# A change to a kernel

A Trainium2 kernel in Tile. Each change is traced through the code before it is run; then its result is given, and at the end why.

## The inputs

From the reference program:

~~~python
D_MODEL = 1024
BATCH = 1
SEQ = 512
DEPTH = 1
MEM_LEN = 256
D_MIX = D_MODEL
HEAD_DIM = 64
SG_WIDTH = D_MIX // 2
SG_GROUPS = SG_WIDTH // HEAD_DIM
SG_CHUNK = 128
NSA_WIDTH = D_MIX - SG_WIDTH
NSA_HEADS = NSA_WIDTH // HEAD_DIM
NSA_KV_HEADS = 2
NSA_GROUP = NSA_HEADS // NSA_KV_HEADS
KV_WIDTH = NSA_KV_HEADS * HEAD_DIM
N_BRANCH = 3
CMP_BLOCK = 32
CMP_STRIDE = 16
CMP_HIDDEN = 256
SLC_BLOCK = 64
SLC_TOPK = 16
WINDOW = 512
Q_BLOCK = 128
FORCE_SCORE = 1e4
IN_COLS = 2 * SG_WIDTH + NSA_WIDTH + 6 * KV_WIDTH + NSA_HEADS * N_BRANCH
MEM_HEADS = 4
MEM_HEAD_DIM = 128
D_FF = 4 * D_MODEL
EPS = 1e-6
DEPTH_2 = 2
GRID_W = 64
CTX_LEN = 256
D_FF_2 = ((8 * D_MODEL // 3 + 255) // 256) * 256
HALF_STEP = 0.5
N_MOD = 9
RMS_EPS = 1e-6
NEG_INF = -1e30
CONV_CH = D_MODEL // 4
CONV_K = 3
POOL_CH = D_MODEL // 4
POOL_WINDOWS = (2, 4, 8, 16)
POOL_GROUP = POOL_CH // 4
NA_HEAD_DIM = 64
NA_CH = D_MODEL // 2
NA_HEADS = NA_CH // NA_HEAD_DIM
NA_KH_MAX = 8
NA_KW = 16
NA_QC = 16
def setup_inputs(seed=0):
    out = dict(first_inputs(seed))
    for name, value in second_inputs(seed + 1).items():
        if name != "x":
            out[name + "_2"] = value
    return out
def setup_inputs(seed=0):
    import zlib
    import numpy as np
    out = dict(_drawn_inputs(seed))
    spreads = {}
    factors = {'sg_ln_g': 3.793,
     'sg_ln_b': 8.0,
     'q_norm_g': 5.044,
     'k_norm_g': 4.7,
     'cmp_b1': 4.897,
     'cmp_b2': 2.968,
     'norm_mem_g': 8.0,
     'mem_kv_norm_g': 8.0,
     'mem_q_norm_g': 8.0,
     'mem_k_norm_g': 8.0,
     'ctx_2': 4.169,
     'b_mod_2': 6.71,
     'norm_g_2': 8.0,
     'pool_scale_2': 26.133,
     'rpb_2': 64.0,
     'final_g_2': 8.18}
    for name, (base, spread) in spreads.items():
        noise = np.random.default_rng([zlib.crc32(name.encode()), seed]).standard_normal(out[name].shape)
        drawn = base * np.exp(spread * noise) if base else spread * noise
        out[name] = __import__('jax').numpy.asarray(drawn.astype(out[name].dtype))
    for name, factor in factors.items():
        out[name] = (out[name] * factor).astype(out[name].dtype)
    return out
~~~

## The kernel

This version passes the check below. Parts that the changes do not touch are left out, as marked.

~~~python
from contextlib import ExitStack
import numpy as np
import concourse.bass as bass
import concourse.tile as tile
from concourse import mybir
F32 = mybir.dt.float32
F32R = mybir.dt.float32r
BF16 = mybir.dt.bfloat16
I32 = mybir.dt.int32
AF = mybir.ActivationFunctionType
OP = mybir.AluOpType
AX = mybir.AxisListType.X
T = 512
TC = 256
EPS = 1e-6
NEG = -1e30
# ... lines 17 to 23 left out
class Pack:
    def __init__(self):
        self.arrays = {}
        self.parts = {}
        self.size = {}
        self.pieces = {}
    def add(self, flat, keyed):
        for key, a in keyed:
            p, nk, nc = a.shape
            pos = self.size.get(flat, 0)
            self.pieces[key] = (flat, pos, nk, nc)
            self.parts.setdefault(flat, []).append(np.ascontiguousarray(a).reshape(-1))
            self.size[flat] = pos + a.size
    def done(self):
        for flat, parts in self.parts.items():
            self.arrays[flat] = np.concatenate(parts)
        self.parts = {}
def fm(w, key):
# ... lines 42 to 53 stand in the diff
    for g, n in enumerate(groups):
        a = w[k0 * 128:(k0 + n) * 128].reshape(n, 128, 4, 256).transpose(2, 1, 0, 3)
        out += [((key, g, m), a[m]) for m in range(4)]
        k0 += n
    return out
def cols(v):
    v = np.asarray(v).reshape(-1)
    return v.reshape(-1, 128).T
def constants():
    p = np.arange(128)
    ident = np.eye(128, dtype=np.float32)
    tri = np.where(p[None, :] > p[:, None], np.float32(NEG), np.float32(0))
    t = np.arange(T)
    n = np.arange(31)
    cmp = np.where(n[None, :] * 16 + 31 <= t[:, None], np.float32(0), np.float32(NEG))
    cmp = cmp.reshape(4, 128, 31).transpose(1, 0, 2).reshape(128, 124)
    diag = np.kron(np.eye(2, dtype=np.float32), np.full((64, 64), 1 / 64, np.float32))
    half = np.kron(np.eye(2, dtype=np.float32), np.ones((64, 1), np.float32))
    ones = np.ones((128, 1), np.float32)
    inv = np.stack([np.repeat([1 / WINDOWS[2 * i], 1 / WINDOWS[2 * i + 1]], 64) for i in range(2)], 1)
    edge = np.ones((128, 2, 16), np.float32)
# ... lines 75 to 81 left out
    parts = dict(tri=tri, diag=diag, ident=ident, cmp=cmp, half=half, ones=ones, inv=inv,
                 edge=edge.reshape(128, 32))
    at, off = {}, 0
    for k, a in parts.items():
        at[k] = (off, a.shape[1])
        off += a.shape[1]
    return at, np.concatenate([a.astype(np.float32) for a in parts.values()], axis=1)
def lay_out(i):
    pk = Pack()
    a = pk.arrays
    a["xT"] = i["x"][0].T.reshape(8, 128, T).transpose(1, 0, 2)
    a["memT"] = i["mem"][0].T.reshape(8, 128, TC).transpose(1, 0, 2)
    a["ctxT"] = i["ctx_2"][0].T.reshape(8, 128, TC).transpose(1, 0, 2)
    vec = {
# ... lines 96 to 102 stand in the diff
        "mqg": cols(i["mem_q_norm_g"]), "mkg": cols(i["mem_k_norm_g"]),
        "cb1": cols(i["cmp_b1"]), "cb2": np.concatenate([i["cmp_b2"][0, 0]] * 2)[:, None],
        "sgb": i["sg_b"][0].T,
    }
    at, off = {}, 0
    for k, v in vec.items():
        at[k] = (off, v.shape[1])
        off += v.shape[1]
    a["vecs"] = np.concatenate(list(vec.values()), axis=1)
    rows = np.concatenate([i["sg_ln_g"][0], i["sg_ln_b"][0], i["cmp_b2"][0, 1]])
    a["rows"] = np.repeat(rows[None], 128, axis=0)
    a["sgw"] = i["sg_w"][0].transpose(2, 0, 1)
    a["cw1"] = i["cmp_w1"][0].reshape(2, 4, 4, 128, 256).transpose(0, 1, 3, 2, 4)
    a["cw2"] = i["cmp_w2"][0].reshape(2, 2, 128, 64).transpose(2, 0, 1, 3)
    a["cpos"] = i["cmp_pos"][0].reshape(2, 16, 2, 64).transpose(2, 3, 0, 1).reshape(128, 2, 16)
    pw = np.zeros((2, 2, 128, 128), np.float32)
    for l in range(2):
        for g in range(4):
# ... lines 121 to 128 stand in the diff
    tiles = np.full((2, 3, 128, 8, 256), np.float32(NEG), np.float32)
    for s, j in enumerate((0, 1, 3)):
        key = np.arange(256) + BAND[j]
        if j == 1:
            key = np.concatenate([np.arange(256, 320), np.arange(64, 256)])
        kc, kr = key // 8, key % 8
        c = 16 * j + qc
        start = np.clip(c - 8, 0, 48)
        ok = (kc[None] >= start[:, None]) & (kc[None] < start[:, None] + 16)
        ro = kr[None] - qr[:, None] + 7
        co = np.where(ok, kc[None] - c[:, None] + 15, 0)
        for l in range(2):
            for h in range(8):
                tiles[l, s, :, h] = np.where(ok, rpb[l, h][ro, co], tiles[l, s, :, h])
    a["bias"] = tiles
    w = i["w_in"][0]
    qcol = np.concatenate([np.arange(64) + 1024 + 64 * (4 * h + g) for g in range(4) for h in range(2)])
    kv = 1536
# ... lines 147 to 153 stand in the diff
    pk.add("w1_out", fm(i["w_out"][0], "out"))
    pk.add("w1_mq", fm(i["w_mq"][0], "mq"))
    pk.add("w1_mo", [(("mo", m), np.ascontiguousarray(b)) for m, b in enumerate(
        i["w_mo"][0].reshape(4, 128, 4, 256).transpose(2, 1, 0, 3))])
    pk.add("w1_f1", fm(i["w_ff1"][0], "f1"))
    pk.add("w1_f2", down(i["w_ff2"][0], "f2", GROUPS1))
    for l in range(2):
        for f in range(2):
            wi = i["ffn_w_in_2"][l, f].reshape(8, 128, 2, 22, 128).transpose(3, 2, 1, 0, 4)
# ... lines 163 to 166 left out
        pk.add(f"w2_in{l}", tm(w[:, 2048:], ("v", l), 256))
        pk.add(f"w2_in{l}", fm(np.concatenate([w[:, o:o + 128] for o in
                                                 (1024, 1152, 1280, 1408, 768, 896, 512, 0, 256, 640, 128, 384)],
                                                axis=1), ("x", l)))
# ... lines 171 to 173 left out
    for k in list(a):
        a[k] = np.ascontiguousarray(a[k])
    return pk, at
class Body:
    def __init__(self, ctx, tc, d, out, pk, at, order):
        self.ctx, self.tc, self.nc, self.d, self.out, self.pk, self.at = ctx, tc, tc.nc, d, out, pk, at
        enter = ctx.enter_context
        self.const = enter(tc.tile_pool(name="const", bufs=1))
        self.base = enter(tc.tile_pool(name="base", bufs=1))
        self.wp = enter(tc.tile_pool(name="wp", bufs=3))
        self.tp = enter(tc.tile_pool(name="tp", bufs=5))
        self.sp = enter(tc.tile_pool(name="sp", bufs=14))
        self.pp = enter(tc.tile_pool(name="pp", bufs=5, space=bass.MemoryType.PSUM))
        self.order = order
        self.used = []
        self.dmas = 0
        self.raws = {}
        self.split = []
        self.queue = []
        self.owed = 0.0
        self.late = []
        self.parts, self.mods_done, self.wm = 0, 0, []
    def fill(self, ns):
        self.owed += ns
        while self.owed > 0 and self.queue:
            try:
                self.owed -= next(self.queue[0])
            except StopIteration:
                self.queue.pop(0)
        self.owed = min(self.owed, 0.0)
    def finish(self, gen):
        while gen in self.queue:
            try:
                next(self.queue[0])
            except StopIteration:
                self.queue.pop(0)
    def after(self, n, fn):
        self.late.append([n, fn])
# ... lines 212 to 217 left out
    def flush(self):
        while self.late:
            self.late.pop(0)[1]()
    def mm(self):
        return self.pp.tile([128, 512], F32, tag="mm", name="mm")
    def aux(self):
        return self.pp.tile([128, 512], F32, tag="aux", name="aux", bufs=3)
# ... lines 225 to 228 left out
    def small(self, n=32):
        return self.sp.tile([128, 32], F32, tag="sm", name="sm")[:, :n]
    def fc(self, dt):
        return self.base.tile([128, 4, TC], dt, tag="fc", name="fc", bufs=4)
    def keep(self, n):
        return self.sp.tile([128, 16], F32, tag="kp", name="kp", bufs=8)[:, :n]
    def v(self, key, j=0, n=None):
        off, w = self.at[key]
        return self.vecs[:, off + j:off + j + (w - j if n is None else n)]
    def load_const(self):
        nc, d = self.nc, self.d
        self.cat = constants()[0]
        n = sum(w for _, w in self.cat.values())
        cst = self.const.tile([128, n - 256], F32, name="cst")
# ... lines 243 to 246 left out
        def c(key):
            off, w = self.cat[key]
            return cst[:, off - 256:off - 256 + w]
        self.c = c
        self.vecs = self.const.tile([128, d["vecs"].shape[1]], F32, name="vecs")
# ... lines 252 to 254 left out
        self.tri16 = self.const.tile([128, 128], BF16, name="tri16")
        self.id16 = self.const.tile([128, 128], BF16, name="id16")
        nc.vector.tensor_copy(self.tri16, tri)
        nc.vector.tensor_copy(self.id16, self.ident)
        self.poolw = {}
    def ensure(self, i):
        order = self.order
# ... lines 262 to 276 stand in the diff
                self.nc.vector.tensor_tensor(lo[:, cs], raw[:, cs], hi[:, cs].bitcast(F32), op=OP.subtract)
            self.split.append((hi.rearrange("p (k n) -> p k n", k=nk), lo.rearrange("p (k n) -> p k n", k=nk)))
    def get(self, key, tick=True):
        i = len(self.used)
# ... lines 281 to 287 stand in the diff
                self.tick()
            return [t.rearrange("p (k n) -> p k n", k=nk) for t in w]
        assert self.order[i] == key, (self.order[i], key)
        self.ensure(i + 1)
        if tick:
            self.tick()
        w = self.split[i]
        self.split[i] = None
        return w
    def gemm_fm(self, outs, w, cols=slice(None), first=True, last=True):
        wh, wl = w
        nk = wh.shape[1]
        mmul = self.nc.tensor.matmul
        for k in range(nk):
            s, e = first and k == 0, last and k == nk - 1
            for o, h, l in outs:
                mmul(o, wh[:, k, cols], h[:, k], start=s, stop=False)
                mmul(o, wh[:, k, cols], l[:, k], start=False, stop=False)
            for o, h, l in outs:
                mmul(o, wl[:, k, cols], h[:, k], start=False, stop=e)
    def gemm_tm(self, outs, w, k0, nk_all):
        wh, wl = w
        nk = wh.shape[1]
        mmul = self.nc.tensor.matmul
        for o, h, l in outs:
            for k in range(nk):
# ... lines 314 to 317 left out
    def split_to(self, hi, lo, src, pool=False):
        self.nc.scalar.copy(hi, src)
        (self.nc.gpsimd if pool else self.nc.vector).tensor_tensor(lo, src, hi.bitcast(F32), op=OP.subtract)
    def rsqrt(self, v, n):
# ... lines 322 to 324 left out
        for _ in range(3):
# ... lines 326 to 333 left out
    def sq_add(self, ss, x, first):
        if first:
            self.nc.scalar.activation(ss, x, AF.Square)
        else:
            t = self.t2(x.shape[-1])
            self.nc.scalar.activation(t, x, AF.Square)
            self.nc.vector.tensor_tensor(ss, ss, t, op=OP.add)
    def new_ss(self, n):
        return self.base.tile([128, n], F32, tag=f"ss{n}", name="ss")
    def col_rstd(self, ss, n, dim):
        nb = n // 128
        p = self.aux()
        for b in range(nb):
            self.nc.tensor.matmul(p[:, b:b + 1], ss[:, b * 128:(b + 1) * 128], self.c("ones"), start=True, stop=True)
        return self.rstd(p[:, :nb], nb, 1.0 / dim)
    def spread(self, y, nb, p=None, j0=0, step=1):
        p = self.aux() if p is None else p
        for b in range(nb):
            j = j0 + b * step
            self.nc.tensor.matmul(p[:, b * 128:(b + 1) * 128], y[:, j:j + 1].to_broadcast([128, 128]), self.ident,
                                  start=True, stop=True)
        return p
    def norm(self, x, n, ss, g, sh, hh, hl):
        nc = self.nc
        y = self.col_rstd(ss, n, 1024)
        yield 0
        p = self.spread(y, n // 128)
        for k in range(8):
            t = self.t2(n)
            nc.vector.scalar_tensor_tensor(t, x[:, k], g[:, k:k + 1], p[:, :n], op0=OP.mult, op1=OP.mult)
            if sh is None:
                self.split_to(hh[:, k], hl[:, k], t, k % 2)
            else:
                nc.scalar.activation(hh[:, k], t, AF.Identity, bias=sh[:, k:k + 1])
                nc.vector.scalar_tensor_tensor(hl[:, k], t, sh[:, k:k + 1], hh[:, k].bitcast(F32),
# ... lines 369 to 371 left out
    def norm_now(self, a, b, *args):
# ... lines 373 to 376 left out
        for _ in it:
            self.fill(b / 4)
    def new_h(self, c=False):
        n, s = (TC, "c") if c else (T, "")
        return (self.base.tile([128, 8, n], F32R, tag="hh" + s, name="hh"),
                self.base.tile([128, 8, n], F32R, tag="hl" + s, name="hl"))
# ... lines 383 to 431 stand in the diff
        self.need_mods(l, 3 * i + 1)
        m = self.mod[:, l, s]
        gs = self.small(8)
        nc.vector.scalar_tensor_tensor(gs, m[:, (3 * i + 1) * 8:(3 * i + 2) * 8], 1.0, self.v("g2", (l * 3 + i) * 8, 8),
                                       op0=OP.add, op1=OP.mult)
        return gs, m[:, 3 * i * 8:(3 * i + 1) * 8]
    def gate(self, l, s, i):
        m = self.mod[:, l, s, (3 * i + 2) * 8:(3 * i + 3) * 8]
        if i == 1:
            return m
        g = self.const.tile([128, 8], F32, tag=f"gate{s}", name="gate", bufs=2)
# ... lines 443 to 455 left out
    def block1(self):
        nc, d, base, tc = self.nc, self.d, self.base, self.tc
        x = base.tile([128, 8, T], F32, tag="x", name="x")
        ss = self.new_ss(T)
# ... lines 460 to 472 stand in the diff
            with tc.tile_pool(name="mix1", bufs=1) as mp:
                k_t = mp.tile([128, 2, T], F32, name="k_t")
                v2 = mp.tile([128, 4, 256], F32, name="v2")
                q_t = mp.tile([128, 4, T], F32, name="q_t")
# ... lines 477 to 483 left out
                for t, key in ((pos, "cpos"), (w2, "cw2"), (rows, "rows"), (sgw, "sgw")):
                    nc.sync.dma_start(t, d[key])
                nc.gpsimd.affine_select(sgw, sgw, pattern=[[0, 8], [1, 128]], compare_op=OP.is_ge, fill=0.0, base=0,
                                        channel_multiplier=-1)
                gg = self.const.tile([128, 3], F32, name="gg")
                nc.vector.tensor_scalar(gg, self.v("kg"), self.v("qg"), 64 ** -0.5, op0=OP.mult, op1=OP.mult)
                ksp = []
                for i in range(2):
                    ksp.append(self.fc(F32).rearrange("p k n -> p (k n)")[:, :1008].rearrange("p (j n) -> p j n", j=16))
                    nc.gpsimd.tensor_copy(ksp[i][:, :, 62], pos[:, i])
                    p = self.mm()
                    self.gemm_fm([(p, hh, hl)], self.get(("in", i)))
# ... lines 496 to 505 left out
                self.project_k(hh, hl, k_t, gg)
                st_q = self.const.tile([128, 32], F32, name="st_q")
                self.project_q(hh, hl, q_t, st_q)
                self.project_vg(hh, hl, v2, gates)
# ... lines 510 to 514 left out
                for key, dst in (("v", vv), ("u", u)):
                    for cc in range(2):
                        ps = [self.mm() for _ in range(4)]
                        for half in range(2):
                            self.gemm_tm([(ps[b][:, :256], hh[:, :, b * 128:(b + 1) * 128], hl[:, :, b * 128:(b + 1) * 128])
                                          for b in range(4)], self.get((key, cc, half)), 4 * half, 8)
# ... lines 521 to 536 left out
            ss = self.new_ss(T)
# ... lines 538 to 543 left out
            hh, hl = self.new_h()
            self.norm_now(FILL_A, FILL_B, x, T, ss, self.v("mem_g"), None, hh, hl)
            mh, ml = self.new_h()
            self.mem_attention(hh, hl, mh, ml)
        ss = self.new_ss(T)
        for mp_ in range(4):
            w = self.get(("mo", mp_))
            for s in range(2):
                m = 2 * mp_ + s
                p = self.mm()
                self.gemm_fm([(p, mh[:, :4], ml[:, :4])], w, cols=slice(128 * s, 128 * s + 128))
# ... lines 555 to 557 left out
                self.sq_add(ss, x[:, m], m == 0)
        hh, hl = self.new_h()
        self.norm_now(FILL_A, FILL_B, x, T, ss, self.v("ffn_g"), None, hh, hl)
        self.ffn1(hh, hl)
    def project_k(self, hh, hl, k_t, gg):
        nc = self.nc
        st = self.aux()
        for i in range(2):
            p = self.mm()
            self.gemm_fm([(p, hh, hl)], self.get(("in", 2 + i)))
            nc.scalar.copy(k_t[:, i], p)
            sq = self.t2()
            nc.scalar.activation(sq, p, AF.Square)
            for b in range(4):
                nc.tensor.matmul(st[:, (i * 4 + b) * 2:(i * 4 + b) * 2 + 2], sq[:, b * 128:(b + 1) * 128], self.c("half"),
                                 start=True, stop=True)
        y = self.rstd(st[:, :16], 16, 1.0 / 64)
        for i in range(2):
            p = self.mm()
            for b in range(4):
                for h in range(2):
                    j = (i * 4 + b) * 2 + h
                    nc.tensor.matmul(p[64 * h:64 * h + 64, b * 128:(b + 1) * 128], y[:, j:j + 1].to_broadcast([128, 64]),
                                     self.ident, start=True, stop=True)
            nc.vector.scalar_tensor_tensor(k_t[:, i], k_t[:, i], gg[:, 1 + i:2 + i], p, op0=OP.mult, op1=OP.mult)
    def project_q(self, hh, hl, q_t, st_q):
        nc = self.nc
        st = self.aux()
        for g in range(4):
            p = self.mm()
            self.gemm_fm([(p, hh, hl)], self.get(("in", 4 + g)))
            nc.scalar.copy(q_t[:, g], p)
            sq = self.t2()
            nc.scalar.activation(sq, p, AF.Square)
            for b in range(4):
                j = b * 8 + 2 * g
                nc.tensor.matmul(st[:, j:j + 2], sq[:, b * 128:(b + 1) * 128], self.c("half"), start=True, stop=True)
        nc.vector.tensor_copy(st_q, self.rstd(st[:, :32], 32, 1.0 / 64))
# ... lines 596 to 604 stand in the diff
        g = gates.rearrange("p b n -> p (b n)")
        nc.vector.tensor_scalar(g, g, 1.0, None, op0=OP.add)
        nc.vector.reciprocal(g, g)
    def compress(self, ksp, w2, kc, vc, rows, gg):
        nc = self.nc
        for i in range(2):
            ps = [self.aux(), self.aux()]
            for q in range(4):
                w1 = self.fc(F32)
                nc.sync.dma_start(w1, self.d["cw1"][i, q])
                for mt in range(2):
                    for j in range(4):
                        nc.tensor.matmul(ps[mt][:, :63], w1[:, j, mt * 128:(mt + 1) * 128], ksp[i][:, 4 * q + j],
                                         start=q == 0 and j == 0, stop=q == 3 and j == 3)
                yield 1700
            bias = self.small(2)
            ht = self.tc_(64), self.tc_(64)
            for mt in range(2):
                nc.vector.tensor_tensor(bias[:, mt:mt + 1], ps[mt][:, 62:63], self.v("cb1", 2 * i + mt, 1), op=OP.add)
                nc.scalar.activation(ht[mt][:, :62], ps[mt][:, :62], AF.Gelu_apprx_tanh, bias=bias[:, mt:mt + 1])
# ... lines 625 to 628 left out
            o = self.aux()
            if i == 0:
# ... lines 631 to 638 left out
                p2 = self.aux()
# ... lines 640 to 661 left out
    def spatial(self, u, vv, sgw, mh, ml):
# ... lines 663 to 670 left out
        ss = self.small(4)
# ... lines 672 to 703 left out
    def nsa(self, q_t, k_t, v2, gates, kc, vc, st_q, mh, ml):
# ... lines 705 to 708 left out
        P, PT, st = {}, {}, {}
        cur = {}
        def cmp_a(un):
            b, h = un[:2]
            hs = slice(64 * h, 64 * h + 64)
# ... lines 714 to 733 left out
        def cmp_b(un):
# ... lines 735 to 738 left out
            pt = self.t2()
            nc.scalar.copy(pt[:31], t[:31])
            PT[un] = pt
        def cmp_c(un):
            b, h = un[:2]
            if h == 0:
                cur["O"] = self.base.tile([128, T], F32, tag="o", name="o", bufs=2)
            pt = PT.pop(un)
# ... lines 747 to 753 left out
        def a(un):
# ... lines 755 to 760 left out
            hs = slice(64 * h, 64 * h + 64)
# ... lines 762 to 770 left out
        def bb(un):
# ... lines 772 to 776 left out
            for k in range(b + 1):
                nc.tensor.transpose(t[:, k * 128:(k + 1) * 128], P[un][:, k * 128:(k + 1) * 128], self.ident)
            PT[un] = self.t2(n)
            nc.scalar.copy(PT[un], t)
            del P[un]
        def cc(un):
# ... lines 783 to 785 left out
            if br == 0 and g == 0:
                cur["po"] = self.aux()
            po = cur["po"]
            o = po[:, (br * 4 + g) * 64:(br * 4 + g + 1) * 64]
            for k in range(b + 1):
                nc.tensor.matmul(o, PT[un][:, k * 128:(k + 1) * 128], v2[:, k, br * 128 + 64 * h:br * 128 + 64 * h + 64],
                                 start=k == 0, stop=k == b)
            del PT[un]
            if br == 1 and g == 3:
                w = self.small(8)
                nc.vector.reciprocal(w, st[b, h])
                oh = cur["O"][:, 256 * h:256 * h + 256].rearrange("p (g n) -> p g n", g=4)
                for i in range(2):
# ... lines 799 to 801 left out
                    nc.vector.tensor_tensor(t, po[:, 256 * i:256 * i + 256].rearrange("p (g n) -> p g n", g=4),
                                            wi.unsqueeze(2).to_broadcast([128, 4, 64]), op=OP.mult)
                    nc.vector.tensor_tensor(oh, oh, t, op=OP.add)
                if h == 1:
                    O = cur["O"]
                    ss = self.small(1)
                    sq = self.t2()
                    nc.scalar.activation(sq, O, AF.Square, accum_out=ss)
                    y = self.keep(1)
                    nc.vector.tensor_copy(y, self.rstd(ss, 1, 1.0 / 512))
                    self.after(5, lambda: self.to_fm(O, y, 4, b, self.v("out_g", 4, 4), mh, ml))
        yield from self.pipeline(units, a, bb, cc)
    def mem_kv(self, mem):
        nc = self.nc
        self.mk = self.b1.tile([128, 4, TC], F32, name="mk")
        self.mv = self.b1.tile([128, 2, T], F32, name="mv")
        ss = self.new_ss(TC)
        for k in range(8):
            self.sq_add(ss, mem[:, k], k == 0)
        hh, hl = self.new_h(True)
        yield 1500
        for _ in self.norm(mem, TC, ss, self.v("kv_g"), None, hh, hl):
            yield 1500
        gm = self.const.tile([128, 1], F32, name="gm")
        nc.vector.tensor_scalar(gm, self.v("mkg"), self.v("mqg"), 128 ** -0.5, op0=OP.mult, op1=OP.mult)
# ... lines 827 to 833 stand in the diff
            yield 2600
            a = self.aux()
            for b in range(2):
                nc.tensor.matmul(a[:, b:b + 1], sq[:, b * 128:(b + 1) * 128], self.c("ones"), start=True, stop=True)
            nc.vector.tensor_copy(st[:, 2 * h:2 * h + 2], a[:, :2])
        y = self.b1.tile([128, 8], F32, name="mky")
        nc.vector.tensor_copy(y, self.rstd(st, 8, 1.0 / 128))
        for c in range(2):
# ... lines 842 to 848 stand in the diff
        for h in range(4):
            p = self.spread(y, 2, j0=2 * h)
            nc.vector.scalar_tensor_tensor(self.mk[:, h], self.mk[:, h], gm, p[:, :TC], op0=OP.mult, op1=OP.mult)
            yield 600
    def mem_attention(self, hh, hl, mh, ml):
        nc = self.nc
        with self.tc.tile_pool(name="matt", bufs=1) as mp:
            q = mp.tile([128, 4, T], F32, name="mq")
            st = self.aux()
            for h in range(4):
                p = self.mm()
                self.gemm_fm([(p, hh, hl)], self.get(("mq", h)))
# ... lines 861 to 864 left out
                for b in range(4):
                    nc.tensor.matmul(st[:, 4 * h + b:4 * h + b + 1], sq[:, b * 128:(b + 1) * 128], self.c("ones"),
# ... lines 867 to 870 left out
            P, PT, po = {}, {}, {}
            def a(un):
                h, b = un
                p = self.mm()[:, :TC]
                nc.tensor.matmul(p, q[:, h, b * 128:(b + 1) * 128], self.mk[:, h], start=True, stop=True)
                m = self.small(1)
                nc.vector.reduce_max(m, p, axis=AX)
                rr = r[:, 4 * h + b:4 * h + b + 1]
                nc.vector.tensor_scalar(m, m, rr, -1.0, op0=OP.mult, op1=OP.mult)
                pr = self.t2(TC)
                s = self.small(2)
                nc.scalar.activation(pr, p, AF.Exp, bias=m, scale=rr, accum_out=s[:, :1])
                nc.vector.reciprocal(s[:, 1:2], s[:, :1])
                nc.vector.tensor_scalar(pr, pr, s[:, 1:2], None, op0=OP.mult)
                P[un] = pr
            def bb(un):
                h, b = un
                if b == 0:
                    PT[h] = mp.tile([128, 2, T], F32, tag="mpt", name="mpt", bufs=2)
                t = self.mm()
                for k in range(2):
                    nc.tensor.transpose(t[:, k * 128:(k + 1) * 128], P[un][:, k * 128:(k + 1) * 128], self.ident)
                nc.scalar.copy(PT[h][:, :, b * 128:(b + 1) * 128], t[:, :256].rearrange("p (k n) -> p k n", k=2))
                del P[un]
            def cc(un):
# ... lines 896 to 905 left out
    def ffn1(self, hh, hl):
        nc, x = self.nc, self.x
        with self.tc.tile_pool(name="ffn1", bufs=2) as fp:
            G = {}
# ... lines 910 to 961 left out
    def ffn2(self, l, f, with_x, with_c):
# ... lines 963 to 970 left out
        G = {}
# ... lines 972 to 975 left out
        def dn(g, which, final):
            tiles, n = G[g]
# ... lines 978 to 991 left out
        both = list(range(len(streams)))
        for g, n in enumerate(GROUPS2):
            tiles = [[tile4(st[0]) for _ in "hl"] for st in streams]
            G[g] = tiles, n
            for jj in range(n):
                out = []
                c = self.aux() if with_c else None
                for half in range(2):
                    o = [self.mm()] if with_x else []
                    if with_c:
                        o.append(c[:, TC * half:TC * half + TC])
                    self.gemm_fm([(p, st[3][0], st[3][1]) for p, st in zip(o, streams)], self.get((("a", l, f), j, half), with_x))
                    out.append(o)
                    if half == 0:
                        yield cost
                for (s, N, _, _), a, b, (gh, gl) in zip(streams, out[0], out[1], tiles):
# ... lines 1008 to 1016 left out
        if with_x:
            self.ss = self.new_ss(T)
# ... lines 1019 to 1023 left out
    def norm_x(self, l, i):
        gs, sh = self.mods(l, 0, i)
        self.h = self.new_h()
        self.norm_now(FILL_A, FILL_B, self.x, T, self.ss, gs, sh, *self.h)
    def norm_c(self, l, i):
# ... lines 1029 to 1032 left out
        for _ in self.norm(self.xc, TC, self.ssc, g, sh, *self.hc):
            yield 1500
    def kv_x(self, l, k_t, v_t):
        nc = self.nc
        hh, hl = self.h
        for m in range(4):
            p = self.mm()
            self.gemm_fm([(p, hh, hl)], self.get((("k", l), m)))
            nc.scalar.copy(k_t[:, m], p)
        for c in range(2):
            ps = [self.mm() for _ in range(4)]
            for half in range(2):
                self.gemm_tm([(ps[b][:, :256], hh[:, :, b * 128:(b + 1) * 128], hl[:, :, b * 128:(b + 1) * 128])
                              for b in range(4)], self.get((("v", l), c, half)), 4 * half, 8)
# ... lines 1047 to 1055 stand in the diff
        for m in range(4):
            p = self.mm()[:, :TC]
            self.gemm_fm([(p, hh, hl)], self.get((("k", l), m), False))
            nc.scalar.copy(k_t[:, m], p)
            yield 2600
        for c in range(2):
            ps = [self.mm() for _ in range(2)]
            for half in range(2):
                self.gemm_tm([(ps[b][:, :256], hh[:, :, b * 128:(b + 1) * 128], hl[:, :, b * 128:(b + 1) * 128])
                              for b in range(2)], self.get((("v", l), c, half), False), 4 * half, 8)
                yield 2600
            for b in range(2):
                nc.scalar.copy(v_t.rearrange("p k n -> p (k n)")[:, b * T + 256 * c:b * T + 256 * c + 256], ps[b][:, :256])
    def mixers(self, l, n, h, q_t, y_t, perm):
        nc = self.nc
        hh, hl = h
# ... lines 1072 to 1074 left out
        def piece(m):
            p = self.mm()[:, :n]
            self.gemm_fm([(p, hh, hl)], self.get((("x", l), m), perm))
# ... lines 1078 to 1083 left out
        if l not in self.poolw:
            self.poolw[l] = self.const.tile([128, 2, 128], F32, tag="poolw", name="poolw", bufs=1)
            nc.sync.dma_start(self.poolw[l], self.d["poolw"][:, l])
        inv, edge = self.c("inv"), self.c("edge").rearrange("p (i e) -> p i e", i=2)
        for i in range(2):
# ... lines 1089 to 1095 left out
            mid = slice(8, 8 + n)
# ... lines 1097 to 1113 left out
            def project(i=i, w=w):
                p2 = self.mm()[:, :n]
                nc.tensor.matmul(p2, self.poolw[l][:, i], w[:, mid], start=True, stop=True)
                nc.scalar.activation(rows(y_t[:, 2 + i]), flat(p2), AF.Copy, scale=self.v("pscale", 2 * l + i, 1))
            todo.append(project)
            if i:
                todo.pop(0)()
        for i in range(2):
# ... lines 1122 to 1126 left out
            if todo:
                todo.pop(0)()
# ... lines 1129 to 1134 left out
            nc.vector.scalar_tensor_tensor(a[:, 1:], g[:, :n - 1], cw[0], a[:, 1:], op0=OP.mult, op1=OP.add)
            nc.vector.scalar_tensor_tensor(a[:, :n - 1], g[:, 1:], cw[2], a[:, :n - 1], op0=OP.mult, op1=OP.add)
            pb = piece(8 + 3 * i)
            nc.vector.tensor_tensor(rows(y_t[:, i]), rows(pb), flat(a), op=OP.mult)
            yield n * 10
    def attend(self, q_t, k_t, v_t, kc, vc, l, nb, mixed, pool, tmp):
        nc = self.nc
        units = [(j, hd) for j in range(nb) for hd in range(8)]
        P, PT, cur, bias = {}, {}, {}, {}
        vcf = vc.rearrange("p k n -> p (k n)").rearrange("p (b n) -> p b n", b=2)
        def a(un):
            j, hd = un
            t, hs = hd // 2, slice(64 * (hd % 2), 64 * (hd % 2) + 64)
            q = q_t[hs, t, j * 128:(j + 1) * 128]
            p = self.mm()
            s = self.keep(4)
            pr = tmp()
            if k_t is not None:
                if hd % 2 == 0:
                    bias[0] = pool.tile([128, 2, 256], F32, tag="bias", name="bias", bufs=2)
                    nc.sync.dma_start(bias[0], self.d["bias"][l, (0, 1, 1, 2)[j], :, hd:hd + 2])
                if j in (0, 3):
                    nc.tensor.matmul(p[:, :256], q, k_t[hs, t, BAND[j]:BAND[j] + 256], start=True, stop=True)
                else:
                    b0 = BAND[j]
                    nc.tensor.matmul(p[:, :64], q, k_t[hs, t, b0 + 192:b0 + 256], start=True, stop=True)
                    nc.tensor.matmul(p[:, 64:256], q, k_t[hs, t, b0:b0 + 192], start=True, stop=True)
                nc.tensor.matmul(p[:, 256:], q, kc[hs, t], start=True, stop=True)
                nc.vector.tensor_tensor_reduce(pr[:, :256], p[:, :256], bias[0][:, hd % 2], 1.0, -3e38, OP.add, OP.max, s[:, 0:1])
                nc.vector.reduce_max(s[:, 1:2], p[:, 256:], axis=AX)
                m = self.small(1)
                nc.vector.tensor_scalar(m, s[:, 0:1], s[:, 1:2], -1.0, op0=OP.max, op1=OP.mult)
                nc.scalar.activation(pr[:, :256], pr[:, :256], AF.Exp, bias=m, accum_out=s[:, 2:3])
                nc.scalar.activation(pr[:, 256:], p[:, 256:], AF.Exp, bias=m, accum_out=s[:, 3:4])
                P[un] = pr, s
            else:
                nc.tensor.matmul(p[:, :256], q, kc[hs, t], start=True, stop=True)
                nc.vector.reduce_max(s[:, 0:1], p[:, :256], axis=AX)
                nc.vector.tensor_scalar(s[:, 1:2], s[:, 0:1], -1.0, None, op0=OP.mult)
                nc.scalar.activation(pr[:, :256], p[:, :256], AF.Exp, bias=s[:, 1:2], accum_out=s[:, 2:3])
                P[un] = pr, s
        def bb(un):
            j, hd = un
            pr, s = P[un]
            nk = 4 if k_t is not None else 2
            t = self.mm()
            for k in range(nk):
                nc.tensor.transpose(t[:, k * 128:(k + 1) * 128], pr[:, k * 128:(k + 1) * 128], self.ident)
            PT[un] = self.t2() if nk == 4 else tmp()
            nc.scalar.copy(PT[un][:, :nk * 128], t[:, :nk * 128])
            if hd == 0:
                cur["r", j] = self.keep(8)
            r = cur["r", j][:, hd:hd + 1]
            if nk == 4:
# ... lines 1189 to 1192 left out
            P[un] = r
        def cc(un):
            j, hd = un
            if hd == 0:
                cur["po"] = self.aux()
                cur["O"] = self.base.tile([128, T], F32, tag="o" if k_t is not None else "oc", name="o", bufs=2 if k_t is not None else 1)
# ... lines 1199 to 1210 stand in the diff
                O = cur["O"]
                for h in range(8):
                    nc.vector.tensor_scalar(O[:, 64 * h:64 * h + 64], cur["po"][:, 64 * h:64 * h + 64], cur[h], None,
                                            op0=OP.mult)
                self.after(2, lambda: self.to_fm(O, None, 4, j, None, *mixed()))
        yield from self.pipeline(units, a, bb, cc)
        self.flush()
    def mix_out(self, l, s, n, x, ss, mh, ml):
# ... lines 1219 to 1221 left out
        for m in range(8):
            p = self.mm()[:, :n]
            self.gemm_fm([(p, mh, ml)], self.get((("o", l), m), s == 0))
            nc.vector.scalar_tensor_tensor(x[:, m], p, gate[:, m:m + 1], x[:, m], op0=OP.mult, op1=OP.add)
            self.sq_add(ss, x[:, m], m == 0)
            yield n * 10
    def mix2(self, l):
# ... lines 1229 to 1235 stand in the diff
                with tc.tile_pool(name=f"mixb{l}", bufs=1) as mb:
                    y_t = mb.tile([128, 4, T], F32, name="y2")
                    work = self.mixers(l, T, self.h, q_t, y_t, True)
                    for n, _ in enumerate(work):
                        self.fill(FILL_MIX)
                        if n == 8:
                            break
                    while not self.kv_ready[l]:
# ... lines 1244 to 1247 left out
                    att = self.attend(q_t, k_t, v_t, self.kc, self.vc, l, 4, lambda: out, pool, tmp)
                    for n, _ in enumerate(work):
# ... lines 1250 to 1255 left out
                with tc.tile_pool(name=f"att{l}", bufs=4) as ap:
                    ring.append(ap)
                    for c in att:
                        self.fill(FILL_NA)
        self.ss = self.new_ss(T)
        self.run(self.mix_out(l, 0, T, self.x, self.ss, mh, ml))
# ... lines 1262 to 1267 left out
    def run(self, gen):
        for _ in gen:
            pass
    def block2(self):
        nc, tc = self.nc, self.tc
        self.norm_x(0, 0)
        for l in range(2):
            for f in range(2):
                both = (l, f) in ((0, 1), (1, 0))
                with tc.tile_pool(name=f"ffn{l}{f}", bufs=2) as self.fp:
# ... lines 1278 to 1299 left out
def emit(tc, ctx, d, out, pk, at, order, upto=2):
# ... lines 1301 to 1308 left out
def program(pk, at, upto=2):
    import concourse.bacc as bacc
    order = None
    for _ in range(2):
# ... lines 1313 to 1324 left out
    pk, at = lay_out({k: np.asarray(v) for k, v in inputs.items()})
# ... lines 1326 to 1329 left out
~~~

## The check

Each version is built for the chip and then run in the instruction-level simulator with its race detector on. The run must end, and the outputs must be finite and agree with the reference within bounds. A version can fail by a data race, a semaphore race, a deadlock, NaN or inf, wrong values, a read of memory that it has not written, or a refusal by the build. The simulator fills memory that was never written with NaN and refuses most reads of bytes that still belong to an earlier tile. Tile gives a tile its slot at its first write; tiles of one tag take their slots in the order in which the code first writes them, while other ready work may be reordered; a deadlock over slots is found when the kernel is built.

## Change 1, to the kernel above

~~~diff
--- before.py
+++ after.py
@@ -42,12 +42,12 @@
     nk = w.shape[0] // 128
     a = w.reshape(nk, 128, w.shape[1] // 128, 128).transpose(2, 1, 0, 3)
     return [((key, m), a[m]) for m in range(a.shape[0])]
-def tm(w, key, nc):
+def tm(w, key, nc, parts=2):
     nk = w.shape[0] // 128
     out = []
     for c in range(w.shape[1] // nc):
         a = w[:, c * nc:(c + 1) * nc].reshape(nk, 128, nc).transpose(1, 0, 2)
-        out += [((key, c, 0), a[:, :nk // 2]), ((key, c, 1), a[:, nk // 2:])]
+        out += [((key, c, h), b) for h, b in enumerate(np.split(a, parts, axis=1))]
     return out
 def down(w, key, groups):
     out, k0 = [], 0
@@ -96,7 +96,7 @@
         "mix_g": cols(i["norm_mix_g"]), "mem_g": cols(i["norm_mem_g"]), "kv_g": cols(i["mem_kv_norm_g"]),
         "ffn_g": cols(i["norm_ffn_g"]), "out_g": cols(i["mix_out_g"]), "g2": cols(i["norm_g_2"]),
         "fin_g": cols(i["final_g_2"]), "bmod": cols(i["b_mod_2"]),
-        "c": cols(i["c_2"]), "cc": cols(i["c_ctx_2"]), "pscale": cols(i["pool_scale_2"]),
+        "pscale": cols(i["pool_scale_2"]),
         "conv": cols(i["conv_w_2"]),
         "qg": np.concatenate([i["q_norm_g"][0]] * 2)[:, None],
         "kg": np.concatenate([i["k_norm_g"][0]] * 2, axis=1).T,
@@ -121,8 +121,8 @@
             s = 64 * (g % 2)
             pw[l, g // 2, s:s + 64, s:s + 64] = i["pool_w_2"][l, g]
     a["poolw"] = pw.transpose(2, 0, 1, 3)
-    wm = i["w_mod_2"].reshape(2, 4, 2, 128, 36, 256).transpose(0, 4, 1, 3, 2, 5)
-    a["wmod"] = wm
+    a["wmod"] = i["w_mod_2"].reshape(2, 2, 512, 72, 128).transpose(0, 3, 1, 4, 2)
+    a["crow"] = np.repeat(np.stack([i["c_2"].reshape(1024), i["c_ctx_2"].reshape(1024)])[None], 128, axis=0)
     rpb = i["rpb_2"]
     qp = np.arange(128)
     qc, qr = qp // 8, qp % 8
@@ -147,7 +147,7 @@
     pk.add("w1_in", fm(np.concatenate([w[:, kv:kv + 256], w[:, kv + 256:kv + 384], w[:, kv + 512:kv + 640],
                                          w[:, qcol]], axis=1), "in"))
     pk.add("w1_in", tm(np.concatenate([w[:, kv + 384:kv + 512], w[:, kv + 640:kv + 768], w[:, 2304:]], axis=1),
-                         "vg", 280))
+                         "vg", 280, 4))
     pk.add("w1_in", tm(w[:, 512:1024], "v", 256) + tm(w[:, :512], "u", 256))
     wk = i["w_mkv"][0]
     pk.add("w1_kv", fm(wk[:, :512], "mk") + tm(wk[:, 512:], "mv", 256))
@@ -262,15 +262,15 @@
         while len(self.split) <= min(i, len(order) - 1):
             while self.dmas < len(order) and self.dmas < len(self.split) + 3:
                 flat, pos, nk, nc = self.pk.pieces[order[self.dmas]]
-                raw = self.wp.tile([128, 1120], F32, tag="raw", name="raw", bufs=3)[:, :nk * nc]
+                raw = self.wp.tile([128, 1024], F32, tag="raw", name="raw", bufs=3)[:, :nk * nc]
                 self.nc.sync.dma_start(raw, self.d[flat][pos:pos + 128 * nk * nc].rearrange("(p n) -> p n", p=128))
                 self.raws[self.dmas] = raw
                 self.dmas += 1
             n = len(self.split)
             _, _, nk, nc = self.pk.pieces[order[n]]
             raw = self.raws.pop(n)
-            hi = self.wp.tile([128, 1120], F32R, tag="whi", name="whi")[:, :nk * nc]
-            lo = self.wp.tile([128, 1120], F32R, tag="wlo", name="wlo")[:, :nk * nc]
+            hi = self.wp.tile([128, 1024], F32R, tag="whi", name="whi")[:, :nk * nc]
+            lo = self.wp.tile([128, 1024], F32R, tag="wlo", name="wlo")[:, :nk * nc]
             mid = nk // 2 * nc
             for cs in (slice(0, mid), slice(mid, nk * nc)):
                 self.nc.scalar.copy(hi[:, cs], raw[:, cs])
@@ -281,7 +281,7 @@
         self.used.append(key)
         if self.order is None:
             _, _, nk, nc = self.pk.pieces[key]
-            w = [self.wp.tile([128, 1120], F32R, tag=t, name=t)[:, :nk * nc] for t in ("whi", "wlo")]
+            w = [self.wp.tile([128, 1024], F32R, tag=t, name=t)[:, :nk * nc] for t in ("whi", "wlo")]
             for t in w:
                 self.nc.gpsimd.memset(t.bitcast(F32), 0.0)
             if tick:
@@ -383,49 +383,35 @@
     def wmod_setup(self):
         nc = self.nc
         self.mod = self.const.tile([128, 2, 2, 72], F32, name="mod")
-        self.sc = self.const.tile([128, 2, 8], F32, name="silu_c")
-        nc.scalar.activation(self.sc[:, 0], self.v("c"), AF.Silu)
-        nc.scalar.activation(self.sc[:, 1], self.v("cc"), AF.Silu)
+        self.sc = self.const.tile([128, 2, 1024], F32, name="silu_c")
+        nc.sync.dma_start(self.sc, self.d["crow"])
+        nc.scalar.activation(self.sc, self.sc, AF.Silu)
     def tick(self):
-        for _ in range(2 if self.parts < 40 else 1):
-            i, q = divmod(self.parts, 4)
-            self.parts += 1
-            if q == 2 and 0 < i <= 72:
-                self.wmod_end()
-                self.mods_done = i
-            if i < 72:
-                self.wmod_part(i, q)
-    def wmod_part(self, i, q):
-        nc = self.nc
-        l, j = divmod(i, 36)
-        ns = 1 if l == 1 and j >= 20 else 2
-        if q == 0:
-            acc = [self.wp.tile([128, 256], F32, tag=f"acc{s}", name="acc", bufs=2) for s in range(ns)]
-            self.wm.append((l, j, acc))
-        acc = self.wm[-1][2]
-        w = self.wp.tile([128, 2, 256], F32, tag="wm", name="wm", bufs=2)
-        nc.sync.dma_start(w, self.d["wmod"][l, j, q])
-        for k in range(2):
-            for s in range(ns):
-                c = self.sc[:, s, 2 * q + k:2 * q + k + 1]
-                if q == 0 and k == 0:
-                    nc.vector.tensor_scalar(acc[s], w[:, k], c, None, op0=OP.mult)
-                else:
-                    nc.vector.scalar_tensor_tensor(acc[s], w[:, k], c, acc[s], op0=OP.mult, op1=OP.add)
-    def wmod_end(self):
-        nc = self.nc
-        l, j, acc = self.wm.pop(0)
-        ns = len(acc)
-        p = self.aux()
+        for _ in range(2 if self.parts < 48 else 1):
+            if self.parts < 288:
+                self.wmod_part(*divmod(self.parts, 2))
+                self.parts += 1
+    def wmod_part(self, i, half):
+        nc = self.nc
+        l, j = divmod(i, 72)
+        if half == 0 and j % 8 == 0:
+            self.wm = self.const.tile([128, 2, 2, 8], F32, tag="modp", name="modp", bufs=2)
+        w = self.wp.tile([128, 512], F32, tag="wm", name="wm", bufs=2)
+        nc.sync.dma_start(w, self.d["wmod"][l, j, half])
+        ks = slice(512 * half, 512 * half + 512)
+        ns = 1 if l == 1 and j >= 40 else 2
         for s in range(ns):
-            for h in range(2):
-                nc.tensor.matmul(p[:, 2 * s + h:2 * s + h + 1], acc[s][:, h * 128:(h + 1) * 128], self.c("ones"),
-                                 start=True, stop=True)
-        for s in range(ns):
-            nc.vector.tensor_tensor(self.mod[:, l, s, 2 * j:2 * j + 2], p[:, 2 * s:2 * s + 2],
-                                    self.v("bmod", l * 72 + 2 * j, 2), op=OP.add)
+            o = w if s == ns - 1 else self.wp.tile([128, 512], BF16, tag="wj", name="wj", bufs=1)
+            nc.vector.tensor_tensor_reduce(o, w, self.sc[:, s, ks], 1.0, 0.0, OP.mult, OP.add,
+                                           self.wm[:, half, s, j % 8:j % 8 + 1])
+        if half == 1 and j % 8 == 7:
+            o = self.mod[:, l, :ns, j - 7:j + 1]
+            b = self.v("bmod", l * 72 + j - 7, 8).unsqueeze(1).to_broadcast([128, ns, 8])
+            nc.vector.tensor_tensor(o, self.wm[:, 0, :ns], self.wm[:, 1, :ns], op=OP.add)
+            nc.vector.tensor_tensor(o, o, b, op=OP.add)
+            self.mods_done = 9 * l + j // 8 + 1
     def need_mods(self, l, row):
-        while self.mods_done < 36 * l + 4 * (row + 1):
+        while self.mods_done < 9 * l + row + 1:
             self.tick()
     def mods(self, l, s, i):
         nc = self.nc
@@ -460,13 +446,13 @@
         for k in range(8):
             nc.sync.dma_start(x[:, k], d["xT"][:, k])
         self.load_const()
+        for k in range(8):
+            self.sq_add(ss, x[:, k], k == 0)
         if self.order:
             self.ensure(0)
+        self.wmod_setup()
         mem = base.tile([128, 8, TC], F32, tag="xc", name="mem")
         nc.sync.dma_start(mem, d["memT"])
-        for k in range(8):
-            self.sq_add(ss, x[:, k], k == 0)
-        self.wmod_setup()
         hh, hl = self.new_h()
         self.norm_now(0, 0, x, T, ss, self.v("mix_g"), None, hh, hl)
         with tc.tile_pool(name="b1", bufs=1) as self.b1:
@@ -596,9 +582,9 @@
     def project_vg(self, hh, hl, v2, gates):
         nc = self.nc
         ps = [self.mm() for _ in range(4)]
-        for half in range(2):
+        for part in range(4):
             self.gemm_tm([(ps[b][:, :280], hh[:, :, b * 128:(b + 1) * 128], hl[:, :, b * 128:(b + 1) * 128])
-                          for b in range(4)], self.get(("vg", 0, half)), 4 * half, 8)
+                          for b in range(4)], self.get(("vg", 0, part)), 2 * part, 8)
         for b in range(4):
             nc.scalar.copy(v2[:, b], ps[b][:, :256])
             nc.scalar.activation(gates[:, b], ps[b][:, 256:280], AF.Exp, scale=-1.0)
@@ -827,7 +813,7 @@
         st = self.b1.tile([128, 8], F32, name="mkst")
         for h in range(4):
             p = self.mm()[:, :TC]
-            self.gemm_fm([(p, hh, hl)], self.get(("mk", h), False))
+            self.gemm_fm([(p, hh, hl)], self.get(("mk", h)))
             nc.vector.tensor_copy(self.mk[:, h], p)
             sq = self.t2(TC)
             nc.scalar.activation(sq, p, AF.Square)
@@ -842,7 +828,7 @@
             ps = [self.mm() for _ in range(2)]
             for half in range(2):
                 self.gemm_tm([(ps[b][:, :256], hh[:, :, b * 128:(b + 1) * 128], hl[:, :, b * 128:(b + 1) * 128])
-                              for b in range(2)], self.get(("mv", c, half), False), 4 * half, 8)
+                              for b in range(2)], self.get(("mv", c, half)), 4 * half, 8)
                 yield 2600
             for b in range(2):
                 nc.scalar.copy(self.mv[:, b, c * 256:(c + 1) * 256], ps[b][:, :256])
@@ -1047,9 +1033,6 @@
             cs = slice(256 * c, 256 * c + 256)
             for b in range(4):
                 nc.scalar.copy(v_t[:, b, cs], ps[b][:, :256])
-        for e in range(2):
-            nc.gpsimd.tensor_copy(v_t[:64, 4 + e], v_t[:64, 2 + e])
-            nc.gpsimd.tensor_copy(v_t[64:, 4 + e], v_t[64:, e])
     def kv_c(self, l, k_t, v_t):
         nc = self.nc
         hh, hl = self.hc
@@ -1199,12 +1182,16 @@
             hs = slice(64 * hd, 64 * hd + 64)
             o = cur["po"][:, hs]
             if k_t is not None:
-                loc = ((0, 1), (4, 1), (5, 2), (2, 3))[j]
-                vs = [v_t[:, b, hs] for b in loc] + [vcf[:, b, hs] for b in range(2)]
+                lo, hi, every = slice(0, 64), slice(64, 128), slice(0, 128)
+                vs = (((0, 0, every), (1, 1, every)), ((0, 2, lo), (0, 0, hi), (1, 1, every)),
+                      ((0, 3, lo), (0, 1, hi), (1, 2, every)), ((0, 2, every), (1, 3, every)))[j]
+                vs = [(PT[un][ps, k * 128:(k + 1) * 128], v_t[ps, b, hs]) for k, b, ps in vs]
             else:
-                vs = [vcf[:, b, hs] for b in range(2)]
-            for k, v in enumerate(vs):
-                nc.tensor.matmul(o, PT[un][:, k * 128:(k + 1) * 128], v, start=k == 0, stop=k == len(vs) - 1)
+                vs = []
+            n = 2 if k_t is not None else 0
+            vs += [(PT[un][:, (n + b) * 128:(n + b + 1) * 128], vcf[:, b, hs]) for b in range(2)]
+            for k, (pt, v) in enumerate(vs):
+                nc.tensor.matmul(o, pt, v, start=k == 0, stop=k == len(vs) - 1)
             cur[hd] = P.pop(un)
             del PT[un]
             if hd == 7:
@@ -1229,7 +1216,7 @@
         nc, tc = self.nc, self.tc
         with tc.tile_pool(name=f"mixa{l}", bufs=1) as ma:
             k_t = ma.tile([128, 4, T], F32, name="k2")
-            v_t = ma.tile([128, 6, T], F32, name="v2")
+            v_t = ma.tile([128, 4, T], F32, name="v2")
             q_t = ma.tile([128, 4, T], F32, name="q2")
             self.kv_x(l, k_t, v_t)
             with tc.tile_pool(name=f"bias{l}", bufs=2) as pool:
~~~

### Trace

1. Hunks in order.
- `tm` gains `parts`; "vg" is cut into 4 pieces.
- `vecs` loses "c" and "cc"; offsets in `at` are recomputed.
- `wmod` gets a new layout; new DRAM array `crow` [128,2,1024].
- Tags raw/whi/wlo shrink from 1120 to 1024 columns.
- `silu_c` grows to [128,2,1024]; `tick`, `wmod_part`, `need_mods` are rewritten: new tags modp, wj, reshaped wm; acc tags and the `aux` use go.
- block1 reorders `sq_add`, `wmod_setup` and the mem DMA.
- `project_vg` runs 4 parts.
- `mem_kv` gets now tick.
- `kv_x` loses the GpSimd copies; `v2` drops to 4 blocks; `attend.cc` uses 64-partition matmuls into `cur["po"]` (aux tag).

2. Do the pieces fit 1024 columns? "vg": w_in has 2328 columns, so 128+128+24 = 280; `np.split(a, 4, axis=1)` gives [128,2,280] = 560. `fm` pieces are 8×128 = 1024, `tm` at 256 is 4×256, "mo" 4×256. In `ensure`, nk=2 gives `mid` = 280, two halves of 280. `down` pieces are n×256; GROUPS1/2 are not printed, but 1120 already bounded n at 4. In `project_vg`, k0 = 0,2,4,6 with nk=2 covers 0..7 of `nk_all` 8. The flag lines 314 to 317 are left out. The four `ps` tiles hold 4 of 5 mm slots as before.

3. wmod layout. w_mod is [l,1024,9216]; reshape gives (l, half, k512, j72, p128), and `transpose(0,3,1,4,2)` gives [l,j,half,p,k]. `d["wmod"][l,j,half]` is [128,512] with rows of 2 KiB contiguous. Partition p is output column j*128+p, matching `cols(b_mod)` column l*72+j. `ks` picks silu(c)[512*half:...], the same on every partition through `np.repeat`. The indices agree.

4. Loop by hand. parts=0: i=0, half 0, new modp, writes `wm[:,0,s,0]`. parts=1: half 1, `wm[:,1,s,0]`. parts=15: j=7, half 1, all 2×2×8 entries written, `mod[:,0,:2,0:8]` set, `mods_done`=1. parts=143: j=71, `mods_done`=9. parts=224: i=112, l=1, j=40, ns=1; 40 is a multiple of 8, so ns is constant inside a modp group and only `:ns` is read. The old cut was column 2×20 = 40, the same. parts=287: `mods_done`=18. `need_mods(1, 8)` asks 9+8+1 = 18, reachable, so the Python loop ends. `gate` row 3i+2 relies on lines left out or on a `need_mods` not printed; the tick budget is 288 in both versions and two-step ticks last longer (48 against 40), with extra ticks in `mem_kv`, so rows finish no later in emission.

5. In-place reduce. For ns=2, s=0 writes junk to wj (BF16) and reads w; s=1 overwrites w in place after s=0 has read it, a WAR on one tile that Tile tracks. The accumulator goes to F32 `modp`, init 0.0, op add. Is a BF16 main output with add accumulation refused as low precision? The accumulator itself is F32 and DVE computes in fp32; what the builder checks on the main output, the Trainium skill does not say. All SBUF inputs start at partition 0, so no quadrant mismatch. wj with bufs=1 has one writer and no reader, and releases at once; wm bufs=2 is freed by DVE work needing only `silu_c`, written in `wmod_setup` before any `get`. No slot cycle forms from these tags.

6. Space per partition. raw/whi/wlo: 9 slots × 384 B = −3456. acc0/acc1: 4 × 1024 = −4096. vecs −64. wm stays 2048 × 2. wj +1024, modp +256, silu_c +8128. Net about +1792 B throughout; in `mix2`, `v2` −4096. The total cannot be formed from the printed lines.

7. New ticks in `mem_kv`. `tick` runs `after` nothing visible; it emits only DMA and DVE work now and no longer takes an aux bank, so it cannot starve PSUM while `ps` tiles are open. `get` asserts the order, which both passes produce alike.

8. Values in `cc`. Old block 4 = low half of block 2 plus high half of block 0; new j=1 uses (0,2,lo), (0,0,hi), (1,1,every): PT chunk 0 partitions 0..63 against `v_t[0:64,2]`, partitions 64..127 against `v_t[64:128,0]`. Block 5 = low of 3 plus high of 1, matching (0,3,lo), (0,1,hi), then (1,2). j=0 and j=3 are unchanged. Context chunks n+b = 2,3 as before; for `k_t is None`, 0,1. Both operands of each matmul start at the same partition, which is legal. Arithmetically the sums match, and no index of `v_t` exceeds 3.

9. Do the two half matmuls conflict in PSUM? For j=1, hd=0: matmul 0 has lhsT at partitions 0..63 (K=64, row tile 0, `start=True`); matmul 1 has lhsT at partitions 64..127 (row tile 64, `start=False`). Both write `o = cur["po"][:, 0:64]`: one aux tile, one bank, all 128 partitions, the same 64 columns. They are emitted back to back in `for k, (pt, v) in enumerate(vs)`, with the same PT tile and `v_t` already waited on, so no other instruction or semaphore lies between. The Trainium skill, "TensorE: Matmul & The Clock Gate", says matmuls on distinct row groups run concurrently in the array. The Trainium skill, "PSUM — Partial Sum Buffer", says different row tiles cannot access one bank at once, that software must synchronise them, and that two such writes into one bank × quadrant raise the collision error at 4 or more fp32 columns; here there are 64. Tile gives two TensorE instructions queue order only, which does not cover row tiles. The conflict recurs for j=1 and j=2, all 8 heads, both layers.

10. Compared with existing 64-row matmuls: in `a`, heads alternate row tiles, but each unit takes its own `self.mm()` tile, and within one tile all matmuls share `hs`. `project_k` splits output partitions, which are column tiles. The `cc` pair is the first to put two row tiles of 64 rows in one PSUM tile.

11. Removed copies: the GpSimd reads of `v_t` go; `cc` now reads the blocks ScalarE wrote in `kv_x`, all 512 columns of blocks 0..3 over c=0,1, and Tile orders that RAW. The block1 reorder keeps `sq_add` after the x DMAs and `load_const`.

12. Weighing. A build refusal would come first, through the BF16 junk output or 1.8 KiB more SBUF, but neither is shown by the printed lines. Values, indices and slots close. The row-tile pair in `cc` is present on every schedule and unordered beyond the queue, so the forecast is a PSUM bank conflict reported at layer 0, j=1, hd=0; a pass needs the check to overlook it.

Verdict before the run: it fails with a data race (chance of passing: 30 in 100).

### Result

The version failed with a data race.

~~~text
PsumBankConflict: PSUM bank conflict (core 0): PE WRITE(aux_14703) and the earlier PE WRITE(aux_14703) both use PSUM bank 0, partitions 0-31, and nothing orders them: the earlier instruction is PE instruction #7793 and engine PE is only synchronized with PE instructions through #7781. PSUM collision: two Tensor Engine matmuls from different row tiles (stationary operands at SBUF partitions 0 and 64, tiling mode 64x128) write the same PSUM bank quadrant (partitions 0-127 and 0-127) without ordering. The PE array runs different row tiles of one tiling mode concurrently; on trn2 this is NRT error 1004 (PSUM_COLLISION) at 4 or more fp32 columns per matmul and silently wrong sums at 1-2 columns.
Prior Instruction I-14705 :  PE Matmult wait:S[Activation_49]>=1191 out=[dt.float32@aux_14703_set:[[512, 128], [1, 64]]] in=[dt.float32@v2_12156_set+1024:[[2048, 64], [1, 64]], dt.float32@t2_14663_set:[[528, 64], [1, 128]]] start_tensor_calc=True stop_tensor_calc=False tile_size=(64, 128) tile_position=(0, 0) 
Current Instruction I-14706 :  PE Matmult out=[dt.float32@aux_14703_set:[[512, 128], [1, 64]]] in=[dt.float32@v2_12156_set+131072:[[2048, 64], [1, 64]], dt.float32@t2_14663_set+33792:[[528, 64], [1, 128]]] start_tensor_calc=False stop_tensor_calc=False tile_size=(64, 128) tile_position=(64, 0) 
~~~

## Trying a fix

Step 9 found this fault: I-14705 reads `v_t[lo, 2]` and I-14706 `v_t[hi, 0]`, tile positions (0, 0) and (64, 0), both into `aux_14703`. The repair sends the low half to its own `mm` bank and joins the halves on VectorE, since `po` cannot hold both row tiles.

~~~diff
--- before.py
+++ after.py
@@ -1191,4 +1191,10 @@
             n = 2 if k_t is not None else 0
             vs += [(PT[un][:, (n + b) * 128:(n + b + 1) * 128], vcf[:, b, hs]) for b in range(2)]
+            split = k_t is not None and j in (1, 2)
+            if split:
+                pt, v = vs.pop(0)
+                part = self.mm()[:, :64]
+                nc.tensor.matmul(part, pt, v, start=True, stop=True)
+                nc.vector.tensor_scalar(cur["O"][:, hs], part, P[un], None, op0=OP.mult)
             for k, (pt, v) in enumerate(vs):
                 nc.tensor.matmul(o, pt, v, start=k == 0, stop=k == len(vs) - 1)
@@ -1198,6 +1204,9 @@
                 O = cur["O"]
                 for h in range(8):
-                    nc.vector.tensor_scalar(O[:, 64 * h:64 * h + 64], cur["po"][:, 64 * h:64 * h + 64], cur[h], None,
-                                            op0=OP.mult)
+                    oh, ph = O[:, 64 * h:64 * h + 64], cur["po"][:, 64 * h:64 * h + 64]
+                    if split:
+                        nc.vector.scalar_tensor_tensor(oh, ph, cur[h], oh, op0=OP.mult, op1=OP.add)
+                    else:
+                        nc.vector.tensor_scalar(oh, ph, cur[h], None, op0=OP.mult)
                 self.after(2, lambda: self.to_fm(O, None, 4, j, None, *mixed()))
         yield from self.pipeline(units, a, bb, cc)
~~~

`po` now receives only the row tile at 64 and full-height matmuls, and each `part` holds one low-half product. The scaled halves add to the old value. No space is added; `part` takes one of 5 `mm` slots briefly, and `O` is first written at `hd` 0 instead of 7, with 2 slots. What remains is the mixing of 64-row and 128-row matmuls in `po`, and faults that the first one hid. Chance of passing: 80 in 100.

The patched version passed the check.

The run confirms that giving the low half its own bank closes the conflict, though the patched version was not run on a chip. The fault is cured: `v_t` keeps 4 blocks and no GpSimd copy returns. It gives up one `mm` slot for a short time and adds a VectorE multiply per head at j=1 and j=2. "`O` is first written at `hd` 0 instead of 7" holds for those two j alone. "`po` cannot hold both row tiles" is too strict: it may hold both if the two matmuls are ordered by more than TensorE queue order. The scaled halves add to the old value up to fp32 rounding, since each half is now scaled before the sum.

## Why change 1 failed

The rule comes from the Trainium skill, "PSUM — Partial Sum Buffer": different row tiles must not write one bank × quadrant at once, and the kernel itself has to order them. Before the change, blocks `4 + e` joined the two halves, so every matmul into `o` spanned all 128 partitions. By the same page a chip would be harmed: 64 columns is past the 4 at which the error is raised.

The trace in hindsight. Step 9 decided it, and step 10 rightly set the `cc` pair apart from the 64-row matmuls in `a` of `attend` and from the column tiles in `project_k`.

The result settles the doubts of steps 5, 6 and 12: the build accepted the BF16 `wj` output and the SBUF total. Step 2 rested on unprinted `gemm_tm` flags. Step 4 rested on left-out lines for the `gate` rows, and step 10 on left-out lines for `a` in `nsa`. Step 4's "288 in both versions" is right for the calls of `wmod_part` only: the old `tick` set its last `mods_done` at `self.parts` 290, so it needed 291 counts. Its conclusion that rows finish no later does not suffer from this. The trace named no second fault, and the patched version showed none in the check.

To carry over. When two matmuls of one tiling mode use different row tiles, as 64-partition pieces that start at partitions 0 and 64 do, check whether they write the same PSUM bank and quadrant with only TensorE queue order between them.
